# Two-layer trunk of four gated recurrent branches with feed-forward blocks

A Trainium2 kernel in Tile, and a series of changes to it. Each change is traced through the code, then its result is given.

Each of two layers runs four recurrent branches (rwkv, ssm, ret, lru), mixes them through tanh gates, and adds a feed-forward block; `finish` applies the last normalisation and stores the output. Weights arrive through `load_raw` as packs of eight 128 × 128 blocks, are split by `blocks8` into high and low parts, and are multiplied on TensorE as three products per block into PSUM tiles of tag `d`. The rwkv branch works on `C64 = 9` chunks of 64 tokens: `rwkv_inverse` builds the per-chunk matrices, and `rwkv_back` carries the state from chunk to chunk in `SU` and `S`. Between rwkv steps `fill` draws work from the generator `others`, so that the other branches and the gates interleave with the serial chunk loop. Tile pools with a fixed number of slots per tag hold the data, and the framework derives all semaphores from the tracked reads and writes.

## The inputs

The reference program's inputs, by name, type and shape:

~~~text
x: float32 [1, 512, 1024]
meta: float32 [16, 1024]
norm_mix: float32 [2, 1024]
norm_ffn: float32 [2, 1024]
w_in: float32 [2, 1024, 15632]
rwkv_mu: float32 [2, 3328]
rwkv_w2: float32 [2, 64, 1024]
rwkv_a2: float32 [2, 64, 1024]
rwkv_g2: float32 [2, 128, 1024]
rwkv_vec: float32 [2, 6, 1024]
rwkv_rk: float32 [2, 16, 64]
rwkv_v0: float32 [1, 1024]
rwkv_v1: float32 [1, 1024, 32]
rwkv_v2: float32 [1, 32, 1024]
ssm_conv_w: float32 [2, 4, 2048]
ssm_conv_b: float32 [2, 2048]
ssm_dt_bias: float32 [2, 16]
ssm_a_log: float32 [2, 16]
ssm_d: float32 [2, 16]
ssm_norm: float32 [2, 1024]
lru_conv_w: float32 [2, 4, 1024]
lru_conv_b: float32 [2, 1024]
lru_w_gate: float32 [2, 2, 8, 128, 128]
lru_b_gate: float32 [2, 2, 1024]
lru_lambda: float32 [2, 1024]
w_branch: float32 [2, 4, 1024, 1024]
w_out: float32 [2, 1024, 1024]
w_ffn_in: float32 [2, 1024, 5632]
w_ffn_out: float32 [2, 2816, 1024]
final_norm: float32 [1024]
~~~

## The kernel

This version passes the check below. Parts that the changes do not touch are left out, as marked.

~~~python
import math
from contextlib import ExitStack
import numpy as np
import concourse.bacc as bacc
import concourse.bass as bass
import concourse.tile as tile
from concourse import mybir
from concourse.bass_utils import run_bass_kernel_spmd
F32 = mybir.dt.float32
F32R = mybir.dt.float32r
AF = mybir.ActivationFunctionType
ALU = mybir.AluOpType
PSUM = bass.MemoryType.PSUM
MUL, ADD, SUB, MIN, MAX = ALU.mult, ALU.add, ALU.subtract, ALU.min, ALU.max
DEPTH = 2
D = 1024
NT = 8
T = 528
H2 = 264
META = 16
FH = 2816
NF = FH // 128
C64 = 9
PAD = 48
TP = T + PAD
CL = 88
NC = 6
RWKV0, SSM0, RET0, LRU0, GATE0 = 0, 3328, 6416, 9488, 11536
PCOLS = [
    ("nmix", 8), ("nffn", 8), ("fnorm", 8), ("mu", 26), ("w0", 8), ("a0", 8), ("kk", 8), ("ka", 8),
    ("lnw", 8), ("lnb", 8), ("rk", 8), ("v0", 8), ("scw", 64), ("scb", 16), ("snorm", 8), ("dsk", 8),
    ("lcw", 32), ("lcb", 8), ("lbg", 16), ("lam", 8), ("dtb", 1), ("alog", 1),
]
POFF, NPAR = {}, 0
for _n, _c in PCOLS:
    POFF[_n] = NPAR
    NPAR += _c
CCOLS = [("ident", 128), ("ones", 128), ("hb", 128), ("cent", 128), ("tri", 128), ("cau", 88),
         ("qdec", 4 * 88), ("kdec", 4 * 88), ("cdec", 4), ("cos", T), ("sin", T)]
COFF, NCST = {}, 0
for _n, _c in CCOLS:
    COFF[_n] = NCST
    NCST += _c
SOON = 1000
DENSE = 5.4
OTHERS = 8 * (2 * DENSE + 2.6) + DENSE + 4 * (6 * DENSE + 10.4) + 4 * (6 * DENSE + 14.3)
F1, F2, F3 = 48.0, 33.0, 170.0
UV = 2
GK = 2, 3, 3
NCST0 = COFF["qdec"]
def _constants():
    c = np.zeros((128, NCST), np.float32)
    def put(name, a):
        a = np.asarray(a)
        c[: a.shape[0], COFF[name]:COFF[name] + a.shape[1]] = a
    i = np.arange(128)
    blk = (i[:, None] // 64 == i[None, :] // 64).astype(np.float64)
    put("ident", np.eye(128))
    put("ones", np.ones((128, 128)))
    put("hb", blk)
    put("cent", np.eye(128) - blk / 64.0)
    li = i % 64
    strict = (li[:, None] < li[None, :64]).astype(np.float64)
    incl = (li[:, None] <= li[None, :64]).astype(np.float64)
    put("tri", np.concatenate([strict, incl], axis=1))
    j = np.arange(CL)
    put("cau", 1.0 * (j[:, None] <= j[None, :]))
    lg = np.log1p(-np.exp2(-5.0 - np.repeat(np.arange(8), 64))).reshape(4, 128)
    put("qdec", np.exp((j + 1.0) * lg[:, :, None]).transpose(1, 0, 2).reshape(128, 4 * CL))
    put("kdec", 0.125 * np.exp(-(j + 1.0) * lg[:, :, None]).transpose(1, 0, 2).reshape(128, 4 * CL))
    put("cdec", np.exp(CL * lg).T)
    f = np.power(10000.0, -np.arange(32) / 32.0)
    ang = f[:, None] * np.arange(T)[None, :]
    put("cos", np.tile(np.cos(ang), (4, 1)))
    put("sin", np.tile(np.concatenate([-np.sin(ang), np.sin(ang)]), (2, 1)))
    return c
class _Em:
    def __init__(self, ctx, tc, io):
        self.ctx, self.tc, self.nc, self.io = ctx, tc, tc.nc, io
        self.reqs = []
        self.raws, self.nraw = [], 0
        self.wq = None
        self.dq = 0
    def pool(self, name, bufs, space=None, stack=None, side=None):
        kw = {} if space is None else {"space": space}
        if side:
            kw["side"] = side
        return (stack or self.ctx).enter_context(
            self.tc.tile_pool(name=name, bufs=bufs, reuse_waits="tile", **kw))
    def t(self, pool, cols, tag, bufs=None, dt=F32, parts=128):
        shape = [parts] + (list(cols) if isinstance(cols, (list, tuple)) else [cols])
        kw = {} if bufs is None else {"bufs": bufs}
        return pool.tile(shape, dt, tag=tag, name=tag, **kw)
    def soon(self):
        return self.tc.high_priority(offset=SOON)
    def setup(self):
        nc = self.nc
# ... lines 98 to 108 left out
        for i, v in enumerate(vals):
            nc.vector.memset(self.kb[:, i:i + 1], v)
            self.bias[v] = self.kb[:, i:i + 1]
    def c(self, name, rows=slice(0, 128)):
        w = dict(CCOLS)[name]
        return self.cst[rows, COFF[name]:COFF[name] + w]
    def par(self, name, j=0, n=1, rows=slice(0, 128)):
        o = POFF[name] + j
        return self.pt[rows, o:o + n]
    def load_params(self, l):
        self.pt = self.t(self.cp, NPAR, "par")
        self.nc.sync.dma_start(out=self.pt, in_=self.io["par"][l])
    def derive_params(self):
# ... lines 122 to 128 left out
        dv = self.t(self.cp, o, "pard")
        self.der = lambda name, j=0, n=1, rows=slice(0, 128): dv[rows, off[name] + j:off[name] + j + n]
        def ts(out, in_, a, b):
            nc.vector.tensor_scalar(out=out, in0=in_, scalar1=a, scalar2=b, op0=MUL, op1=ADD)
# ... lines 133 to 144 left out
        ts(self.der("nsp", 0, 8), sp, -4.0, 0.0)
        nc.scalar.activation(self.der("nA", rows=slice(0, 16)), self.par("alog", rows=slice(0, 16)), AF.Exp)
        ts(self.der("nA", rows=slice(0, 16)), self.der("nA", rows=slice(0, 16)), -1.0, 0.0)
    def softplus(self, pool, x, n, parts, tag):
        nc = self.nc
# ... lines 150 to 152 left out
        nc.scalar.activation(e, x, AF.Abs)
        nc.scalar.activation(e, e, AF.Exp, scale=-1.0)
        nc.vector.tensor_scalar(out=u, in0=e, scalar1=1.0, scalar2=None, op0=ADD)
        nc.vector.tensor_scalar(out=d, in0=u, scalar1=-1.0, scalar2=None, op0=ADD)
        nc.scalar.activation(u, u, AF.Ln)
        z = self.t(pool, n, tag + "z", bufs=1, parts=parts)
        nc.vector.tensor_scalar(out=z, in0=d, scalar1=0.0, scalar2=None, op0=ALU.is_equal)
        nc.vector.tensor_tensor(out=u, in0=u, in1=z, op=ADD)
        nc.vector.tensor_tensor(out=d, in0=d, in1=z, op=ADD)
        nc.vector.reciprocal(out=d, in_=d)
        nc.vector.tensor_tensor(out=u, in0=u, in1=d, op=MUL)
        nc.vector.tensor_tensor(out=u, in0=u, in1=e, op=MUL)
        nc.vector.scalar_tensor_tensor(out=u, in0=x, scalar=0.0, in1=u, op0=MAX, op1=ADD)
        return u
    def load_raw(self):
        raw = self.t(self.wp, [8, 128], "raw", bufs=3)
        self.nc.sync.dma_start(out=raw, in_=self.io["w"][self.nraw])
        self.nraw += 1
        self.raws.append(raw)
    def blocks8(self, reqs):
        nc = self.nc
        if not self.raws:
            self.load_raw()
        raw = self.raws.pop(0)
        self.reqs.extend(reqs + [None] * (8 - len(reqs)))
        hi = self.t(self.wp, [8, 128], "whi", bufs=3, dt=F32R)
        lo = self.t(self.wp, [8, 128], "wlo", bufs=3, dt=F32R)
        n = len(reqs)
        with self.soon():
            nc.scalar.activation(hi[:, :n], raw[:, :n], AF.Copy)
            nc.vector.tensor_tensor(out=lo[:, :n], in0=raw[:, :n], in1=hi[:, :n].bitcast(F32), op=SUB)
        return hi, lo
    def wide(self, n=T):
        ps = self.t(self.psd, [2, 512], "d")
        return ps[:, :, :H2] if n == T else ps[:, 0:1, :n]
    def bank(self, pool):
        return self.t(pool, 512, "s")
    def dense(self, src, c0, X, nk=8, tok=0, n=T, ncol=128):
        nc = self.nc
        name, idx = src
        ps = self.wide(n)
        for k0 in range(0, nk, 8):
            ks = range(k0, min(nk, k0 + 8))
            hi, lo = self.blocks8([(name, idx, k * 128, c0, ncol) for k in ks])
            for k in ks:
                for w, xi in ((hi, 0), (hi, 1), (lo, 0)):
                    xv = v2(X[k][xi][:, tok:tok + n])
                    for h in range(xv.shape[1]):
                        nc.tensor.matmul(ps[:, h], w[:, k - k0], xv[:, h],
                                         start=(k == 0 and w is hi and xi == 0), stop=(k == nk - 1 and w is lo))
        return ps
    def dense_half(self, ws, X, nk, ts):
        ps = self.t(self.psd, [2, 512], "d")[:, 0, :ts.stop - ts.start]
        for k in range(nk):
            hi, lo = ws[k // 8]
            for w, xi in ((hi, 0), (hi, 1), (lo, 0)):
                self.nc.tensor.matmul(ps, w[:, k % 8], X[k][xi][:, ts],
                                      start=(k == 0 and w is hi and xi == 0), stop=(k == nk - 1 and w is lo))
        return ps
    def split(self, x, hpool, htag, ltag, bufs=None, n=T):
        nc = self.nc
        hi = self.t(hpool, T, htag, bufs=bufs, dt=F32R)[:, :n]
        lo = self.t(hpool, T, ltag, bufs=bufs, dt=F32R)[:, :n]
        nc.scalar.activation(hi, x, AF.Copy)
        nc.vector.tensor_tensor(out=lo, in0=x, in1=hi.bitcast(F32), op=SUB)
        return hi, lo
    def halves(self, pool, pairs, use, rows=128):
        n = pairs[0][1].shape[-1]
        w = H2 if n == T else n
        for o in range(0, n, w):
            ps = self.bank(pool)[:rows, :w]
            for i, (lhsT, rhs) in enumerate(pairs):
                self.nc.tensor.matmul(ps, lhsT, rhs[:, o:o + w], start=(i == 0), stop=(i == len(pairs) - 1))
            with self.soon():
                use(ps, slice(o, o + w))
    def norm_begin(self, wname, n):
        self.nw, self.nn, self.nacc = wname, n, None
        self.U = []
    def norm_add(self, j, s, split=True, eng=None):
        nc = self.nc
        eng = eng or nc.vector
        n = self.nn
        if split:
            hi = self.t(self.hp, T, "hh", dt=F32R)[:, :n]
            lo = self.t(self.hp, T, "hl", dt=F32R)[:, :n]
            nc.scalar.activation(hi, s, AF.Copy, scale=self.par(self.nw, j))
            nc.vector.scalar_tensor_tensor(out=lo, in0=s, scalar=self.par(self.nw, j), in1=hi.bitcast(F32),
                                           op0=MUL, op1=SUB)
            self.U.append((hi, lo))
        sq = self.t(self.np, T, "nsq", bufs=3)[:, :n]
        nc.scalar.activation(sq, s, AF.Square)
        if self.nacc is not None:
            eng.tensor_tensor(out=sq, in0=self.nacc, in1=sq, op=ADD)
        self.nacc = sq
    def norm_end(self):
        r = self.nr = self.t(self.np, T, "nr")[:, :self.nn]
        with self.soon():
            self.halves(self.psm, [(self.c("ones"), self.nacc)], lambda ps, ts: self.nc.scalar.activation(
                r[:, ts], ps, AF.Ln, bias=self.bias[1e-6], scale=1.0 / D))
            self.nc.scalar.activation(r, r, AF.Exp, scale=-0.5)
    def normed(self, j, s):
        y = self.t(self.np, T, "nhn", bufs=2)[:, :self.nn]
        self.nc.vector.scalar_tensor_tensor(out=y, in0=s, scalar=self.par(self.nw, j), in1=self.nr, op0=MUL, op1=MUL)
        return y
    def conv(self, ps, p, tag, wcol, stride, bcol, j, bufs=None):
        nc = self.nc
        xc = self.t(p, T + 3, tag, bufs=bufs)
        nc.gpsimd.memset(xc[:, T:T + 3], 0.0)
        with self.soon():
            nc.scalar.activation(v2(xc[:, :T]), ps, AF.Identity, bias=self.par(bcol, j),
                                 scale=self.par(wcol, 3 * stride + j))
            for d in (1, 2, 3):
                nc.vector.scalar_tensor_tensor(out=v2(xc[:, d:d + T]), in0=ps,
                                               scalar=self.par(wcol, (3 - d) * stride + j),
                                               in1=v2(xc[:, d:d + T]), op0=MUL, op1=ADD)
        return xc[:, :T]
# ... lines 269 to 308 left out
    def ret_consts(self, p):
        n = NCST - NCST0
        self.rc = self.t(p, n, "rc", bufs=1)
        self.nc.gpsimd.dma_start(out=self.rc, in_=self.io["cst"][:, NCST0:])
    def rcc(self, name, rows=slice(0, 128)):
        o, w = COFF[name] - NCST0, dict(CCOLS)[name]
        return self.rc[rows, o:o + w]
    def rope(self, ps, p, tag, dec, j):
# ... lines 317 to 331 left out
        return r
    def transposes(self, src, use):
        nc = self.nc
        k = src.shape[0]
        for a in range(2):
            ps = self.bank(self.psm)[:CL, :3 * k]
            for c in range(3):
                o = (3 * a + c) * CL
                nc.tensor.transpose(ps[:, c * k:c * k + k], src[:, o:o + CL], self.c("ident")[:k, :k])
            with self.soon():
                use(ps, a)
    def ret(self, l, j, X, p, out):
# ... lines 344 to 366 left out
        def halfview(t, a):
            return t[:, 3 * a:3 * a + 3].rearrange("p c x -> p (c x)")
# ... lines 369 to 389 left out
        R = self.t(p, [NC, 128], "R")
# ... lines 391 to 426 left out
    def group(self, fs, after=False):
        for i, f in enumerate(fs):
            ins = f()
            ins = getattr(ins, "ins", ins)
            if i or after:
                self.tc.add_manual_dep(
                    ins, self.glast.name,
                    mybir.DependencyInfo(mybir.DependencyClass.NoSync, mybir.DependencyReason.DATA),
                    reason="accumulation groups of one bank")
            self.glast = ins
    def ssm_common(self, l, X):
        with ExitStack() as st:
            yield from self._ssm_common(l, X, self.pool("dt", 1, stack=st), self.cp)
# ... lines 440 to 478 left out
    def ssm_xbc(self, l, m, X, p, tag):
        nc = self.nc
        ps = self.dense(("w_in", l), SSM0 + 1024 + m * 128, X)
        xc = self.conv(ps, p, tag, "scw", 16, "scb", m)
        th = self.t(p, T, "M", bufs=3)
        nc.scalar.activation(th, xc, AF.Tanh, scale=0.5)
        nc.vector.scalar_tensor_tensor(out=xc, in0=th, scalar=1.0, in1=xc, op0=ADD, op1=MUL)
        return xc
    def ssm(self, l, g, X, p, out):
# ... lines 488 to 516 left out
        BT = self.t(p, [NC, 128], "BT", parts=CL)
# ... lines 518 to 527 left out
        S = self.t(p, [NC, 256], "S")
# ... lines 529 to 545 left out
        for e in range(2):
# ... lines 547 to 549 left out
            for i in range(2):
                acb = self.t(p, T, "acb")
                nc.gpsimd.dma_start(out=acb, in_=self.acd[h0 + i:h0 + i + 1].broadcast_to([128, T]))
                M = self.t(p, T, "M", bufs=3, parts=CL)
# ... lines 554 to 625 left out
        def normed():
            self.X = [self.split(self.normed(j, S[j]), self.hp, "hh", "hl") for j in range(NT)]
            self.r = None
# ... lines 629 to 647 left out
    def rwkv_front(self, l, j, p, q):
# ... lines 649 to 651 left out
        V = slice(PAD, TP)
# ... lines 653 to 668 left out
        E = self.t(q, [C64, 65], "E")
# ... lines 670 to 694 left out
        AR = self.t(q, [C64, 3, 64], "AR", bufs=2)
        bk = self.t(q, [C64, 3, 64], "bk")
        def c3(x):
            return x.rearrange("p (c x) -> p c x", c=C64)
# ... lines 699 to 706 left out
        if l == 0:
            v = self.shift(self.dense(src, RWKV0 + 2048 + j * 128, self.X), p, "v", 16 + j, PAD)
            nc.gpsimd.dma_start(out=self.vfd[j], in_=v[:, V])
        else:
            v = self.t(p, TP + 1, "v")[:, :TP]
            nc.gpsimd.memset(v[:, :PAD], 0.0)
# ... lines 713 to 715 left out
            thv = tha
            self.halves(m, [(sw[0:32, 1], self.t32)], lambda ps, ts: nc.scalar.activation(
                thv[:, ts], ps, AF.Tanh, bias=self.der("hv0", j), scale=0.5))
            nc.vector.tensor_tensor(out=vd, in0=vd, in1=v[:, V], op=SUB)
            nc.vector.scalar_tensor_tensor(out=vd, in0=thv, scalar=1.0, in1=vd, op0=ADD, op1=MUL)
            nc.vector.scalar_tensor_tensor(out=v[:, V], in0=vd, scalar=0.5, in1=v[:, V], op0=MUL, op1=ADD)
        bv = self.t(q, T, "bv", bufs=2)
        vv = v[:, V]
        self.halves(m, [(self.c("hb"), tmp)], lambda ps, ts: nc.vector.scalar_tensor_tensor(
            out=bv[:, ts], in0=ps, scalar=0.5, in1=vv[:, ts], op0=MUL, op1=MUL))
        return g2, AR, bk, Pc, v, bv
    def rwkv_inverse(self, l, j, fr, p, q):
        nc = self.nc
        g2, AR, bk, P, v, bv = fr
        lo, hi = slice(0, 64), slice(64, 128)
        Xm = self.t(q, [C64, 64], "Xm")
        MR = self.t(q, [C64, 2, 64], "MR")
        strict = self.c("tri")[:, :64].unsqueeze(1)
        incl = self.c("tri")[:, 64:].unsqueeze(1)
        blocks = [slice(b, b + 32) for b in range(0, 128, 32)]
        for c0 in range(0, C64, 3):
            cs = slice(c0, c0 + 3)
            for own, opp, h in ((lo, hi, 0), (hi, lo, 1)):
                ps = self.bank(self.psr)[:, :384].rearrange("p (c s x) -> p c s x", c=3, s=2)
                for c in range(c0, c0 + 3):
                    nc.tensor.matmul(ps[:, c - c0], bk[own, c, h:h + 2].rearrange("p s x -> p (s x)"),
                                     AR[own, c, h:h + 2], start=True, stop=True)
                b0, b1 = blocks[2 * h:2 * h + 2]
                nc.vector.tensor_tensor(out=Xm[b1, cs, :32], in0=ps[b1, :, h, 32:],
                                        in1=strict[b1, :, 32:].broadcast_to([32, 3, 32]), op=MUL)
                nc.vector.tensor_tensor(out=Xm[b0, cs], in0=ps[b0, :, h], in1=strict[b0].broadcast_to([32, 3, 64]),
                                        op=MUL)
                nc.vector.tensor_tensor(out=MR[:, cs, h], in0=ps[:, :, 1 - h], in1=incl.broadcast_to([128, 3, 64]),
                                        op=MUL)
                nc.vector.tensor_tensor(out=AR[opp, cs, 2 * h], in0=ps[opp, :, h],
                                        in1=strict[opp].broadcast_to([64, 3, 64]), op=MUL)
        BK = self.t(q, [C64, 2, 64], "BK")
        for c0, n in ((0, 5), (5, 4)):
            for rows, h in ((lo, 0), (hi, 1)):
                ps = self.bank(self.psr).rearrange("p (c x) -> p c x", c=8)
                for c in range(c0, c0 + n):
                    nc.tensor.transpose(ps[:, c - c0], bk[rows, c, h:h + 2].rearrange("p s x -> p (s x)"),
                                        self.c("ident", rows)[:, rows])
                nc.scalar.activation(BK[:, c0:c0 + n, h], ps[:, :n], AF.Copy)
        SU = self.t(q, [C64, 2, 64], "SU")
        nc.gpsimd.memset(SU[lo, 0, 0], 0.0)
        nc.gpsimd.memset(SU[hi, 0, 1], 0.0)
        for c0 in range(0, C64, 8):
            n = min(8, C64 - c0)
            ps = self.bank(self.psr).rearrange("p (c x) -> p c x", c=8)
            for c in range(c0, c0 + n):
                for rows, opp in ((lo, hi), (hi, lo)):
                    nc.tensor.matmul(ps[opp, c - c0], v[rows, c * 64:c * 64 + 64], self.c("cent", rows)[:, rows],
                                     start=True, stop=True)
            nc.scalar.activation(SU[hi, c0:c0 + n, 0], ps[hi, :n], AF.Copy)
            nc.scalar.activation(SU[lo, c0:c0 + n, 1], ps[lo, :n], AF.Copy)
        i = self.ninv
        self.ninv += 1
        xd = self.tc.dram_tile([C64, 128, 32], F32, name=f"xd{i}")
        nd = self.tc.dram_tile([C64, 128, 32], F32, name=f"nd{i}")
        nc.gpsimd.dma_start(out=xd.rearrange("c r t -> r c t"), in_=Xm[:, :, :32])
        nl = 4 * C64
        Xl = self.t(q, 1056, "Xl", parts=nl)
        Nl = self.t(q, 2 * TP, "NS", parts=nl)
# ... lines 780 to 783 left out
        for a in range(31, 0, -1):
            w = 32 - a
            pr = self.t(q, 288, "sm", bufs=2, parts=nl)[:, :a * w].rearrange("p (i t) -> p i t", i=a)
            nc.vector.tensor_tensor(out=pr, in0=X3[:, :a, a:a + 1].broadcast_to([nl, a, w]),
                                    in1=N3[:, a:a + 1, a:].broadcast_to([nl, a, w]), op=MUL)
            nc.vector.tensor_tensor(out=N3[:, :a, a:], in0=N3[:, :a, a:], in1=pr, op=ADD)
        nc.gpsimd.dma_start(out=nd.rearrange("c (g i) t -> (c g) (i t)", g=4), in_=Nl[:, :1024])
        NS = self.t(q, 2 * TP, "NS").rearrange("p (a c x) -> p a c x", a=2, c=C64)
        for h in range(2):
            b0, b1 = blocks[2 * h:2 * h + 2]
            nc.gpsimd.memset(NS[b1, 0, :, :32], 0.0)
            nc.gpsimd.dma_start(out=NS[b0, 0, :, :32], in_=nd[:, b0].rearrange("c r t -> r c t"))
            nc.gpsimd.dma_start(out=NS[b1, 0, :, 32:], in_=nd[:, b1].rearrange("c r t -> r c t"))
        return Xm, MR, BK, SU, NS
    def rwkv_back(self, l, j, fr, iv, p, q):
        nc = self.nc
        g2, AR, bk, P, v, bv = fr
        Xm, MR, BK, SU, NS = iv
        lo, hi = slice(0, 64), slice(64, 128)
        blocks = [slice(b, b + 32) for b in range(0, 128, 32)]
        N, S = NS[:, 0], NS[:, 1]
        NTr, G1 = (self.t(q, [C64, 32], "sm", bufs=2) for _ in range(2))
        nc.vector.transpose(NTr, N[:, :, :32])
        def bank():
            return self.bank(self.psr)[:, :C64 * 32].rearrange("p (c x) -> p c x", c=C64)
        ps = bank()
        for h in range(2):
            b0, b1 = blocks[2 * h:2 * h + 2]
            for c in range(C64):
                nc.tensor.matmul(ps[b1, c], Xm[b0, c, 32:], NTr[b0, c], start=True, stop=True)
            nc.scalar.activation(G1[b1], ps[b1], AF.Copy)
        ps = bank()
        for h in range(2):
            b0, b1 = blocks[2 * h:2 * h + 2]
            for c in range(C64):
                nc.tensor.matmul(ps[b0, c], G1[b1, c], N[b1, c, 32:], start=True, stop=True)
            nc.scalar.activation(N[b0, :, 32:], ps[b0], AF.Copy)
        nc.gpsimd.memset(S[:, 0], 0.0)
        halves = ((lo, 0, 0), (hi, 1, 2))
        for c in range(C64):
            ps = self.bank(self.psr)[:, :64]
            for rows, h, s in halves:
                nc.tensor.matmul(ps[rows], AR[:, c, s], SU[:, c, h], start=True, stop=True)
            G = self.t(q, 64, "G", bufs=2)
            nc.vector.tensor_copy(G, ps)
            ps = self.bank(self.psr)[:, :64]
            for rows, h, s in halves:
                nc.tensor.matmul(ps[rows], N[rows, c], G[rows], start=True, stop=True)
            nc.vector.tensor_copy(SU[lo, c, 0], ps[lo])
            nc.scalar.activation(SU[hi, c, 1], ps[hi], AF.Copy)
            if c == C64 - 1:
                break
            Pc = P[:, c:c + 1]
            if c:
                PS_ = self.t(q, 64, "PS_", bufs=2)
                nc.gpsimd.tensor_scalar(out=PS_, in0=S[:, c], scalar1=Pc, scalar2=None, op0=MUL)
            ps = self.bank(self.psr)[:, :64]
            for rows, h, s in halves:
                nc.tensor.matmul(ps[rows], BK[:, c, h], SU[:, c, h], start=True, stop=True)
            for rows, h in ((lo, 0), (hi, 1)):
                if c:
                    nc.vector.scalar_tensor_tensor(out=SU[rows, c + 1, h], in0=ps[rows], scalar=Pc[rows],
                                                   in1=PS_[rows], op0=MUL, op1=ADD)
                else:
                    nc.vector.tensor_scalar(out=SU[rows, c + 1, h], in0=ps[rows], scalar1=Pc[rows], scalar2=None,
                                            op0=MUL)
                nc.gpsimd.tensor_copy(S[rows, c + 1], SU[rows, c + 1, h])
        y = self.t(p, T, "wy")
        y2 = self.t(p, T, "wy2")
        for c0, c1 in ((0, 8), (8, 9)):
            ps = self.bank(self.psr)
            for rows, h, s in halves:
                for c in range(c0, c1):
                    o = ps[rows, (c - c0) * 64:(c - c0) * 64 + 64]
                    fs = [lambda: nc.tensor.matmul(o, SU[:, c, h], MR[:, c, h], start=(c == 0), stop=True)]
                    if c:
                        fs.insert(0, lambda: nc.tensor.matmul(o, S[rows, c], AR[rows, c, 1], start=True, stop=False))
                    self.group(fs, after=c > c0)
            a = max(c0 * 64, PAD)
            src = ps[:, a - c0 * 64:(c1 - c0) * 64]
            nc.vector.tensor_copy(y[:, a - PAD:c1 * 64 - PAD], src)
            nc.scalar.activation(y2[:, a - PAD:c1 * 64 - PAD], src, AF.Square)
        return y, y2, bv, g2
    def rwkv_finish(self, j, back):
        nc = self.nc
        y, y2, bv, g2 = back
        self.halves(self.psr, [(self.c("hb"), y2)], lambda ps, ts: nc.scalar.activation(
            y2[:, ts], ps, AF.Ln, bias=self.bias[64e-5], scale=1.0 / 64))
        nc.scalar.activation(y2, y2, AF.Exp, scale=-0.5)
        nc.vector.tensor_tensor(out=y, in0=y, in1=y2, op=MUL)
        nc.vector.scalar_tensor_tensor(out=y, in0=y, scalar=self.par("lnw", j), in1=bv, op0=MUL, op1=ADD)
        self.halves(self.psr, [(g2, self.sg)], lambda ps, ts: nc.vector.scalar_tensor_tensor(
            out=y[:, ts], in0=y[:, ts], scalar=self.par("lnb", j), in1=ps, op0=ADD, op1=MUL))
        return y
    def spill(self, name, j, y):
        d = self.tc.dram_tile([128, y.shape[-1]], F32, name=f"{name}{self.l}_{j}")
        self.nc.gpsimd.dma_start(out=d, in_=y)
        return d
    def gate(self, l, b, m, X, tp, tok, n):
        nc = self.nc
        pg = self.dense(("w_in", l), GATE0 + b * D + m * 128, X, tok=tok, n=n)
        th = self.t(tp, T, "gth")[:, :n]
        with self.soon():
            nc.scalar.activation(v2(th), pg, AF.Tanh, scale=0.5)
            return self.spill(f"g{b}", m, th)
    def branch(self, l, b, Yd, Gd, X, M, tp, yp, tok, n):
        nc = self.nc
        Y = []
        for d in Yd:
            y = self.t(yp, T, "yraw", bufs=3)[:, :n]
            nc.gpsimd.dma_start(out=y, in_=d[:, tok:])
            Y.append(self.split(y, yp, "yh", "yl", n=n))
        for m in range(NT):
            th = self.t(tp, T, "gth")[:, :n]
# ... lines 898 to 910 left out
    def others(self, l, X, G, tg, tok, n, YB, YC, YD):
        gates = iter([(b, m) for b in (3, 2, 0, 1) for m in range(NT)])
        def gate(k):
            for _ in range(k):
                b, m = next(gates, (None, None))
                if b is not None:
                    G[b][m] = self.gate(l, b, m, X, tg, tok, n)
                    yield DENSE
        def pool(name):
            self.st2.close()
            self.st2 = ExitStack()
            self.p2 = self.pool(name, 1, stack=self.st2)
        self.st2 = ExitStack()
        pool("lru")
        for j in range(8):
            yield from self.lru(l, j, X, self.p2, YD)
            yield from gate(GK[0])
        self.st2.close()
        yield from self.ssm_common(l, X)
        pool("ret")
        self.ret_consts(self.p2)
        for j in range(4):
            yield from self.ret(l, j, X, self.p2, YC)
            yield from gate(GK[1])
        pool("ssm")
        for g in range(4):
            yield from self.ssm(l, g, X, self.p2, YB)
            yield from gate(GK[2])
    def layer(self, l, S, sst, sd):
        nc = self.nc
        self.l = l
        last = l == DEPTH - 1
        tok = META if last else 0
        n = T - tok
        YA, YB, YC, YD = [], [], [], []
        G = [[None] * NT for _ in range(4)]
        with ExitStack() as st:
            p = self.pool("rwkvp", 1, stack=st, side="right")
            q = self.pool("rwkvq", 1, stack=st, side="right")
            self.rwkv_common(l, S, p)
            fr = self.rwkv_front(l, 0, p, q)
            X = self.X
            sst.close()
            gst = ExitStack()
            tg = self.pool("gates", 1, stack=gst)
            work = self.others(l, X, G, tg, tok, n, YB, YC, YD)
            left, slots = OTHERS + DENSE * min(32, 8 * GK[0] + 4 * GK[1] + 4 * GK[2]), [w for _ in range(NT) for w in (F1, F2)]
            slots[-1] = F3
            def fill():
                nonlocal left
                goal = left * (1 - slots[0] / sum(slots)) if slots else -1e9
                del slots[:1]
                while left > goal:
                    c = next(work, None)
                    if c is None:
                        break
                    left -= c
            for j in range(NT):
                iv = self.rwkv_inverse(l, j, fr, p, q)
                fill()
                bk = self.rwkv_back(l, j, fr, iv, p, q)
                YA.append(self.spill("ya", j, self.rwkv_finish(j, bk)))
                if j + 1 < NT:
                    fr = self.rwkv_front(l, j + 1, p, q)
                fill()
        fill()
        self.st2.close()
        gst.close()
        M = [None] * NT
        yst = ExitStack()
        yp = self.pool("y", 8, stack=yst, side="right")
        tp = self.pool("gate", 3, stack=yst, side="right")
        self.ap = self.pool("acc", 8, stack=yst, side="right")
        for b, y in ((3, YD), (2, YC)):
            for _ in self.branch(l, b, y, G[b], X, M, tp, yp, tok, n):
                pass
        for b, y in ((0, YA), (1, YB)):
            for _ in self.branch(l, b, y, G[b], X, M, tp, yp, tok, n):
                pass
        MX = [self.split(M[m], self.hp, "hh", "hl", n=n) for m in range(NT)]
        yst.close()
        S2 = []
        sst = self.stream()
        with ExitStack() as st:
            p = self.pool("res", 3, stack=st)
            self.norm_begin("nffn", n)
            for m in range(NT):
# ... lines 998 to 1000 left out
                o = self.t(self.sp, T, "acc")[:, :n]
                with self.soon():
                    nc.vector.scalar_tensor_tensor(out=v2(o), in0=ps, scalar=0.5, in1=v2(s), op0=MUL, op1=ADD)
                S2.append(o)
                self.norm_add(m, o)
            self.norm_end()
        with ExitStack() as st:
            p = self.pool("ffn", 22, stack=st)
            X, r = self.U, self.nr
            Fx = []
            for f in range(NF):
                pg = self.dense(("w_ffn_in", l), f * 128, X, n=n)
                g = self.t(p, T, "fg", bufs=2)[:, :n]
# ... lines 1014 to 1019 left out
                nc.vector.tensor_tensor(out=v2(th), in0=pu, in1=v2(th), op=MUL)
                Fx.append(self.split(th, p, "fh", "fl", n=n))
            if last:
                self.norm_begin("fnorm", n)
            else:
                self.load_params(l + 1)
                self.derive_params()
                self.norm_begin("nmix", n)
            for m in range(NT):
                if last and m == NT - 1:
                    self.finish(l, Fx, S2, n)
                    break
                ps = self.dense(("w_ffn_out", l), m * 128, Fx, nk=NF, n=n)
                with self.soon():
                    nc.vector.scalar_tensor_tensor(out=v2(S2[m]), in0=ps, scalar=0.5, in1=v2(S2[m]),
                                                   op0=MUL, op1=ADD)
                self.norm_add(m, S2[m], split=not last)
                if not last:
                    nc.gpsimd.dma_start(out=self.sd1[m], in_=S2[m])
            if not last:
                self.norm_end()
        return S2, sst
    def finish(self, l, Fx, S2, n):
        nc = self.nc
        j, w = NT - 1, n // 2
        ws = [self.blocks8([("w_ffn_out", l, k * 128, j * 128, 128) for k in range(k0, min(NF, k0 + 8))])
              for k0 in range(0, NF, 8)]
        tss = [slice(h * w, (h + 1) * w) for h in range(2)]
        pss = [self.dense_half(ws, Fx, NF, ts) for ts in tss]
        pool = (0, 2, 4)
        for i in pool:
            nc.gpsimd.tensor_scalar(out=S2[i], in0=S2[i], scalar1=self.par(self.nw, i), scalar2=None, op0=MUL)
        for ts, ps in zip(tss, pss):
            with self.soon():
                s = S2[j][:, ts]
                nc.vector.scalar_tensor_tensor(out=s, in0=ps, scalar=0.5, in1=s, op0=MUL, op1=ADD)
                sq = self.t(self.np, w, "fsq", bufs=2)
                nc.scalar.activation(sq, s, AF.Square)
                pr = self.bank(self.psm)[:, :w]
                nc.tensor.matmul(pr, self.c("ones"), self.nacc[:, ts], start=True, stop=False)
                nc.tensor.matmul(pr, self.c("ones"), sq, start=False, stop=True)
                r = self.t(self.np, w, "fr", bufs=2)
                nc.scalar.activation(r, pr, AF.Sqrt, bias=self.bias[1e-6], scale=1.0 / D)
                nc.vector.reciprocal(out=r, in_=r)
            for i in range(NT):
                y = S2[i][:, ts]
                if i in pool:
                    nc.gpsimd.tensor_tensor(out=y, in0=y, in1=r, op=MUL)
                else:
                    nc.vector.scalar_tensor_tensor(out=y, in0=y, scalar=self.par(self.nw, i), in1=r, op0=MUL, op1=MUL)
                (nc.sync if i % 2 else nc.scalar).dma_start(out=self.io["out"][i][:, ts], in_=y)
    def stream(self):
        sst = ExitStack()
        self.sp = self.pool("s", 8, stack=sst)
        self.np = self.pool("norm", 1, stack=sst)
        return sst
    def trunk(self):
        nc = self.nc
        self.setup()
        self.ninv = 0
        S = []
        sst = self.stream()
        self.load_params(0)
        self.norm_begin("nmix", T)
        for j in range(NT):
            s = self.t(self.sp, T, "acc")
            nc.sync.dma_start(out=s, in_=self.io["s0"][j])
            S.append(s)
            if j == 2:
                self.load_raw()
# ... lines 1090 to 1092 left out
        self.derive_params()
        sd = [self.io["s0"][j] for j in range(NT)]
        self.sd1 = [self.tc.dram_tile([128, T], F32, name=f"sd{j}") for j in range(NT)]
        for l in range(DEPTH):
# ... lines 1097 to 1099 left out
def v2(ap):
    return ap.rearrange("p (h t) -> p h t", h=2 if ap.shape[-1] == T else 1)
NBLK = DEPTH * (122 * 8 + 8 + 256 + 64 + 44 * 8 + 24 * 8)
def _params(a):
    par = np.zeros((DEPTH, 128, NPAR), np.float32)
    def put(l, name, v):
        v = v.reshape(-1, 128).T
        par[l, :, POFF[name]:POFF[name] + v.shape[1]] = v
# ... lines 1108 to 1128 left out
def _pack(a, reqs):
    w = np.zeros((NBLK // 8, 128, 8, 128), np.float32)
    for i, r in enumerate(reqs):
        if r is not None:
            name, idx, k0, c0, n = r
            w[i // 8, :, i % 8, :n] = a[name][idx][k0:k0 + 128, c0:c0 + n]
    return w
def kernel(**inputs):
# ... lines 1137 to 1152 left out
    io = {k: nc.dram_tensor(k, v.shape, F32, kind="ExternalInput").ap() for k, v in arrays.items()}
    io["w"] = nc.dram_tensor("w", (NBLK // 8, 128, 8, 128), F32, kind="ExternalInput").ap()
    io["out"] = nc.dram_tensor("out", (NT, 128, T - META), F32, kind="ExternalOutput").ap()
# ... lines 1156 to 1165 left out
~~~

## The check

Each version is built for the chip and then run in the instruction-level simulator with its race detector on. The run must end, and the outputs must be finite and agree with the reference within bounds. A version can fail by a data race (a PSUM bank conflict among them), a semaphore race, a deadlock, NaN or inf, wrong values, a read of memory that it has not written, or a refusal by the build. The simulator fills memory that was never written with NaN and refuses most reads of bytes that still belong to an earlier tile. Tile gives a tile its slot at its first write; tiles of one tag take their slots in the order in which the code first writes them, while other ready work may be reordered; a deadlock over slots is found when the kernel is built.

## Change 1, to the kernel above

~~~diff
--- before.py
+++ after.py
@@ -41,12 +41,13 @@
 for _n, _c in CCOLS:
     COFF[_n] = NCST
     NCST += _c
-SOON = 1000
+SOON = 1500
 DENSE = 5.4
 OTHERS = 8 * (2 * DENSE + 2.6) + DENSE + 4 * (6 * DENSE + 10.4) + 4 * (6 * DENSE + 14.3)
-F1, F2, F3 = 48.0, 33.0, 170.0
-UV = 2
-GK = 2, 3, 3
+F1, F2, F3 = 42.0, 30.0, 130.0
+UV = 1
+FIN = 0
+GK = 1, 3, 3
 NCST0 = COFF["qdec"]
 def _constants():
     c = np.zeros((128, NCST), np.float32)
@@ -165,7 +166,7 @@
         nc.vector.scalar_tensor_tensor(out=u, in0=x, scalar=0.0, in1=u, op0=MAX, op1=ADD)
         return u
     def load_raw(self):
-        raw = self.t(self.wp, [8, 128], "raw", bufs=3)
+        raw = self.t(self.wp, [8, 128], "raw", bufs=2)
         self.nc.sync.dma_start(out=raw, in_=self.io["w"][self.nraw])
         self.nraw += 1
         self.raws.append(raw)
@@ -201,14 +202,18 @@
                         nc.tensor.matmul(ps[:, h], w[:, k - k0], xv[:, h],
                                          start=(k == 0 and w is hi and xi == 0), stop=(k == nk - 1 and w is lo))
         return ps
-    def dense_half(self, ws, X, nk, ts):
-        ps = self.t(self.psd, [2, 512], "d")[:, 0, :ts.stop - ts.start]
-        for k in range(nk):
-            hi, lo = ws[k // 8]
-            for w, xi in ((hi, 0), (hi, 1), (lo, 0)):
-                self.nc.tensor.matmul(ps, w[:, k % 8], X[k][xi][:, ts],
-                                      start=(k == 0 and w is hi and xi == 0), stop=(k == nk - 1 and w is lo))
-        return ps
+    def dense_halves(self, src, c0, X, nk, n):
+        ws = [self.blocks8([(*src, k * 128, c0, 128) for k in range(k0, min(nk, k0 + 8))]) for k0 in range(0, nk, 8)]
+        out = []
+        for h in range(2):
+            ps = self.t(self.psd, [2, 512], "d")[:, 0, :n // 2]
+            out.append(ps)
+            for k in range(nk):
+                hi, lo = ws[k // 8]
+                for w, xi in ((hi, 0), (hi, 1), (lo, 0)):
+                    self.nc.tensor.matmul(ps, w[:, k % 8], X[k][xi][:, h * n // 2:(h + 1) * n // 2],
+                                          start=(k == 0 and w is hi and xi == 0), stop=(k == nk - 1 and w is lo))
+        return out
     def split(self, x, hpool, htag, ltag, bufs=None, n=T):
         nc = self.nc
         hi = self.t(hpool, T, htag, bufs=bufs, dt=F32R)[:, :n]
@@ -967,12 +972,17 @@
                     left -= c
             for j in range(NT):
                 iv = self.rwkv_inverse(l, j, fr, p, q)
+                if j and FIN:
+                    YA.append(self.spill("ya", j - 1, self.rwkv_finish(j - 1, bk)))
                 fill()
                 bk = self.rwkv_back(l, j, fr, iv, p, q)
-                YA.append(self.spill("ya", j, self.rwkv_finish(j, bk)))
+                if not FIN:
+                    YA.append(self.spill("ya", j, self.rwkv_finish(j, bk)))
                 if j + 1 < NT:
                     fr = self.rwkv_front(l, j + 1, p, q)
                 fill()
+            if FIN:
+                YA.append(self.spill("ya", NT - 1, self.rwkv_finish(NT - 1, bk)))
         fill()
         self.st2.close()
         gst.close()
@@ -1041,33 +1051,30 @@
         return S2, sst
     def finish(self, l, Fx, S2, n):
         nc = self.nc
-        j, w = NT - 1, n // 2
-        ws = [self.blocks8([("w_ffn_out", l, k * 128, j * 128, 128) for k in range(k0, min(NF, k0 + 8))])
-              for k0 in range(0, NF, 8)]
-        tss = [slice(h * w, (h + 1) * w) for h in range(2)]
-        pss = [self.dense_half(ws, Fx, NF, ts) for ts in tss]
-        pool = (0, 2, 4)
-        for i in pool:
-            nc.gpsimd.tensor_scalar(out=S2[i], in0=S2[i], scalar1=self.par(self.nw, i), scalar2=None, op0=MUL)
-        for ts, ps in zip(tss, pss):
-            with self.soon():
-                s = S2[j][:, ts]
-                nc.vector.scalar_tensor_tensor(out=s, in0=ps, scalar=0.5, in1=s, op0=MUL, op1=ADD)
-                sq = self.t(self.np, w, "fsq", bufs=2)
-                nc.scalar.activation(sq, s, AF.Square)
-                pr = self.bank(self.psm)[:, :w]
-                nc.tensor.matmul(pr, self.c("ones"), self.nacc[:, ts], start=True, stop=False)
-                nc.tensor.matmul(pr, self.c("ones"), sq, start=False, stop=True)
-                r = self.t(self.np, w, "fr", bufs=2)
-                nc.scalar.activation(r, pr, AF.Sqrt, bias=self.bias[1e-6], scale=1.0 / D)
-                nc.vector.reciprocal(out=r, in_=r)
-            for i in range(NT):
-                y = S2[i][:, ts]
-                if i in pool:
-                    nc.gpsimd.tensor_tensor(out=y, in0=y, in1=r, op=MUL)
+        ps = self.dense_halves(("w_ffn_out", l), (NT - 1) * 128, Fx, NF, n)
+        w = n // 2
+        for j in range(1, NT, 3):
+            nc.gpsimd.tensor_scalar(out=S2[j], in0=S2[j], scalar1=self.par(self.nw, j), scalar2=None, op0=MUL)
+        s = S2[NT - 1]
+        for h in range(2):
+            ts = slice(h * w, (h + 1) * w)
+            nc.vector.scalar_tensor_tensor(out=s[:, ts], in0=ps[h], scalar=0.5, in1=s[:, ts], op0=MUL, op1=ADD)
+            sq = self.t(self.np, w, "fsq", bufs=2)
+            nc.scalar.activation(sq, s[:, ts], AF.Square)
+            pr = self.bank(self.psm)[:, :w]
+            nc.tensor.matmul(pr, self.c("ones"), self.nacc[:, ts], start=True, stop=False)
+            nc.tensor.matmul(pr, self.c("ones"), sq, start=False, stop=True)
+            r = self.t(self.np, w, "fr", bufs=2)
+            nc.scalar.activation(r, pr, AF.Ln, bias=self.bias[1e-6], scale=1.0 / D)
+            nc.scalar.activation(r, r, AF.Exp, scale=-0.5)
+            for j in range(NT):
+                y = self.t(self.np, w, "fy", bufs=8)
+                if j % 3 == 1:
+                    nc.gpsimd.tensor_tensor(out=y, in0=S2[j][:, ts], in1=r, op=MUL)
                 else:
-                    nc.vector.scalar_tensor_tensor(out=y, in0=y, scalar=self.par(self.nw, i), in1=r, op0=MUL, op1=MUL)
-                (nc.sync if i % 2 else nc.scalar).dma_start(out=self.io["out"][i][:, ts], in_=y)
+                    nc.vector.scalar_tensor_tensor(out=y, in0=S2[j][:, ts], scalar=self.par(self.nw, j), in1=r,
+                                                   op0=MUL, op1=MUL)
+                (nc.sync if j % 2 else nc.scalar).dma_start(out=self.io["out"][j][:, ts], in_=y)
     def stream(self):
         sst = ExitStack()
         self.sp = self.pool("s", 8, stack=sst)
~~~

The change retunes scheduling constants, gives `raw` two buffers, adds a disabled `FIN` path, and rewrites `finish` around `dense_halves`, early gpsimd weighting of some `S2` tiles and separate `fy` output tiles. Two things are to be checked: whether two `raw` slots suffice for the weight loads issued ahead of `blocks8`, and whether `S2[NT - 1]` is squared as the unweighted residual sum and its output weighted exactly once.

`blocks8` pops one `raw` per call and reads it twice, in the `activation` that writes `hi` and the `tensor_tensor` that writes `lo`. With `bufs=2` the load of pack k + 2 waits for those two reads of pack k, and neither read needs a later `raw`. For `nk` of 22 `dense_halves` holds three pairs, which fill the three `whi` and three `wlo` slots. Two `raw` slots suffice.

The loop `for j in range(1, NT, 3)` visits 1, 4 and 7, and 7 is `NT - 1`. Tiles 1 and 4 are final when gpsimd multiplies them by `self.par(self.nw, j)`, but `S2[7]` still lacks its feed-forward term. The later `scalar_tensor_tensor` reads `in1=s[:, ts]` and forms 0.5·ps + w·x.

`sq` squares that mixed sum, and `pr` adds it to `self.nacc`, which holds seven unweighted squares. `r` is therefore wrong, and all eight `y` tiles are multiplied by it. For tile 7 the branch `j % 3 == 1` applies `r` alone, so its ps term also stays unweighted. The output is wrong in every feature tile.

Verdict: it gives wrong values.

Result: the version gave wrong values.

~~~text
output 0 (1, 512, 1024): relative error 8.471e-01 (under 2e-2 is asked for); farthest at (0, 165, 612): -17.339141845703125 for -110.0694808959961
~~~

## Change 2, to the kernel above

~~~diff
--- before.py
+++ after.py
@@ -749,6 +749,9 @@
                                         op=MUL)
                 nc.vector.tensor_tensor(out=AR[opp, cs, 2 * h], in0=ps[opp, :, h],
                                         in1=strict[opp].broadcast_to([64, 3, 64]), op=MUL)
+        for rows, h in ((lo, 0), (hi, 1)):
+            b = bk[rows, :, h:h + 2].rearrange("p c s x -> p c (s x)")
+            nc.gpsimd.tensor_tensor(out=b, in0=b, in1=P[rows].unsqueeze(2).broadcast_to([64, C64, 128]), op=MUL)
         BK = self.t(q, [C64, 2, 64], "BK")
         for c0, n in ((0, 5), (5, 4)):
             for rows, h in ((lo, 0), (hi, 1)):
@@ -822,31 +825,26 @@
         halves = ((lo, 0, 0), (hi, 1, 2))
         for c in range(C64):
             ps = self.bank(self.psr)[:, :64]
-            for rows, h, s in halves:
-                nc.tensor.matmul(ps[rows], AR[:, c, s], SU[:, c, h], start=True, stop=True)
+            self.group([lambda rows=rows, h=h, s=s: nc.tensor.matmul(ps[rows], AR[:, c, s], SU[:, c, h], start=True, stop=True)
+                        for rows, h, s in halves[::-1]])
             G = self.t(q, 64, "G", bufs=2)
             nc.vector.tensor_copy(G, ps)
             ps = self.bank(self.psr)[:, :64]
             for rows, h, s in halves:
                 nc.tensor.matmul(ps[rows], N[rows, c], G[rows], start=True, stop=True)
             nc.vector.tensor_copy(SU[lo, c, 0], ps[lo])
-            nc.scalar.activation(SU[hi, c, 1], ps[hi], AF.Copy)
+            nc.vector.tensor_copy(SU[hi, c, 1], ps[hi])
             if c == C64 - 1:
                 break
-            Pc = P[:, c:c + 1]
-            if c:
-                PS_ = self.t(q, 64, "PS_", bufs=2)
-                nc.gpsimd.tensor_scalar(out=PS_, in0=S[:, c], scalar1=Pc, scalar2=None, op0=MUL)
             ps = self.bank(self.psr)[:, :64]
-            for rows, h, s in halves:
-                nc.tensor.matmul(ps[rows], BK[:, c, h], SU[:, c, h], start=True, stop=True)
+            self.group([lambda rows=rows, h=h, s=s: nc.tensor.matmul(ps[rows], BK[:, c, h], SU[:, c, h], start=True, stop=True)
+                        for rows, h, s in halves[::-1]])
             for rows, h in ((lo, 0), (hi, 1)):
                 if c:
-                    nc.vector.scalar_tensor_tensor(out=SU[rows, c + 1, h], in0=ps[rows], scalar=Pc[rows],
-                                                   in1=PS_[rows], op0=MUL, op1=ADD)
+                    nc.vector.scalar_tensor_tensor(out=SU[rows, c + 1, h], in0=S[rows, c], scalar=P[rows, c:c + 1],
+                                                   in1=ps[rows], op0=MUL, op1=ADD)
                 else:
-                    nc.vector.tensor_scalar(out=SU[rows, c + 1, h], in0=ps[rows], scalar1=Pc[rows], scalar2=None,
-                                            op0=MUL)
+                    nc.vector.tensor_copy(SU[rows, c + 1, h], ps[rows])
                 nc.gpsimd.tensor_copy(S[rows, c + 1], SU[rows, c + 1, h])
         y = self.t(p, T, "wy")
         y2 = self.t(p, T, "wy2")
~~~

The change multiplies two of the three `bk` slots per partition half by `P` on gpsimd before the `BK` transposes, drops `PS_`, rewrites the state update, and orders two matmul pairs with `group`. Two things are to be checked: whether the scaled slots of `bk` are written and are exactly those transposed into `BK`, and whether `SU[rows, c + 1, h]` receives each term scaled by `P` once.

For `(lo, 0)` the multiply covers slots 0 and 1 of `bk` on partitions 0–63, for `(hi, 1)` slots 1 and 2 on partitions 64–127. The matmuls above it, unchanged from the passing kernel, read exactly `bk[own, c, h:h + 2]`, so these slots are written. Tracked dependences put the multiply after those matmuls and before the transposes. The transposes read `bk[rows, c, h:h + 2]` for the same two pairs, so `BK` holds scaled values only, while `Xm`, `MR` and `AR` come from unscaled ones.

Partition p of `bk` becomes column p mod 64 of `BK[:, c, h]`, and as the stationary operand that column yields row p of `ps`. `ps[rows]` is thus already P times the product. For `c` of 1 to 7 the update forms `S[rows, c]` × `P[rows, c:c + 1]` + `ps[rows]`, one factor on each term. At `c == 0` the old state is zero, so the plain copy of `ps[rows]` is the whole decayed state.

Each grouped pair writes `ps[hi]` and `ps[lo]`, disjoint partitions, with `start=True, stop=True`, so its order changes no value.

Verdict: it passes the check.

Result: the version passed the check.

## Change 3, on top of change 2

~~~diff
--- before.py
+++ after.py
@@ -814,19 +814,19 @@
             b0, b1 = blocks[2 * h:2 * h + 2]
             for c in range(C64):
                 nc.tensor.matmul(ps[b1, c], Xm[b0, c, 32:], NTr[b0, c], start=True, stop=True)
-            nc.scalar.activation(G1[b1], ps[b1], AF.Copy)
+            nc.vector.tensor_copy(G1[b1], ps[b1])
         ps = bank()
         for h in range(2):
             b0, b1 = blocks[2 * h:2 * h + 2]
             for c in range(C64):
                 nc.tensor.matmul(ps[b0, c], G1[b1, c], N[b1, c, 32:], start=True, stop=True)
-            nc.scalar.activation(N[b0, :, 32:], ps[b0], AF.Copy)
+            nc.vector.tensor_copy(N[b0, :, 32:], ps[b0])
         nc.gpsimd.memset(S[:, 0], 0.0)
         halves = ((lo, 0, 0), (hi, 1, 2))
         for c in range(C64):
             ps = self.bank(self.psr)[:, :64]
-            self.group([lambda rows=rows, h=h, s=s: nc.tensor.matmul(ps[rows], AR[:, c, s], SU[:, c, h], start=True, stop=True)
-                        for rows, h, s in halves[::-1]])
+            for rows, h, s in halves:
+                nc.tensor.matmul(ps[rows], AR[:, c, s], SU[:, c, h], start=True, stop=True)
             G = self.t(q, 64, "G", bufs=2)
             nc.vector.tensor_copy(G, ps)
             ps = self.bank(self.psr)[:, :64]
~~~

The change moves the copies into `G1[b1]` and `N[b0, :, 32:]` to the vector engine and issues the `AR` matmul pair in a plain loop, lower rows first, without `group`. Two things are to be checked: whether the two `AR` matmuls give the same `ps` in whichever order they run, and whether `G1` and `N` are complete before the matmuls that read them.

In the `AR` pair the `lo` matmul writes `ps[lo]` from `AR[:, c, 0]` and `SU[:, c, 0]`, and the `hi` matmul writes `ps[hi]` from `AR[:, c, 2]` and `SU[:, c, 1]`. Each has `start=True, stop=True`, and the outputs lie in quadrants 0–1 and 2–3. By the Trainium skill's PSUM page a start clears bits only in the quadrants written, so neither order disturbs the other half. `G` reads all of `ps` and depends on both. No later `group` call needs the dropped pair: the `BK` call sets `self.glast` with its own first matmul, and in the output loop `after` is false at `c0`.

Nine matmuls fill `ps[b1]` before `nc.vector.tensor_copy(G1[b1], ps[b1])` reads it, and the second loop's matmuls read `G1[b1, c]` behind that write. Likewise nine fill `ps[b0]` before the copy into `N[b0, :, 32:]`, and the chunk loop's `N[rows, c]` overlaps that write and waits for it. `NTr` and `G1` hold the two `sm` slots, so neither displaces the other. Both copies move fp32 unchanged.

Verdict: it passes the check.

Result: the version passed the check.

## Change 4, to the kernel above

~~~diff
--- before.py
+++ after.py
@@ -749,6 +749,9 @@
                                         op=MUL)
                 nc.vector.tensor_tensor(out=AR[opp, cs, 2 * h], in0=ps[opp, :, h],
                                         in1=strict[opp].broadcast_to([64, 3, 64]), op=MUL)
+        for rows, h in ((lo, 0), (hi, 1)):
+            b = bk[rows, :, h:h + 2].rearrange("p c s x -> p c (s x)")
+            nc.gpsimd.tensor_tensor(out=b, in0=b, in1=P[rows].unsqueeze(2).broadcast_to([64, C64, 128]), op=MUL)
         BK = self.t(q, [C64, 2, 64], "BK")
         for c0, n in ((0, 5), (5, 4)):
             for rows, h in ((lo, 0), (hi, 1)):
@@ -822,8 +825,8 @@
         halves = ((lo, 0, 0), (hi, 1, 2))
         for c in range(C64):
             ps = self.bank(self.psr)[:, :64]
-            for rows, h, s in halves:
-                nc.tensor.matmul(ps[rows], AR[:, c, s], SU[:, c, h], start=True, stop=True)
+            self.group([lambda rows=rows, h=h, s=s: nc.tensor.matmul(ps[rows], AR[:, c, s], SU[:, c, h], start=True, stop=True)
+                        for rows, h, s in halves[::-1]])
             G = self.t(q, 64, "G", bufs=2)
             nc.vector.tensor_copy(G, ps)
             ps = self.bank(self.psr)[:, :64]
~~~

The change multiplies the used slots of `bk` by `P` on gpsimd before the `BK` transposes, and orders the `AR` matmul pair with `group`, upper rows first. Two things are to be checked: whether the `AR` pair fills both halves of `ps` before `G` copies it, and whether the product of `BK` and `SU` carries `P` exactly once when it reaches `SU[rows, c + 1, h]`.

The grouped `AR` pair writes `ps[hi]` first and then `ps[lo]`, each as a single matmul with `start=True, stop=True` on its own 64 partitions. The lambdas bind `rows`, `h` and `s` as defaults and run before `ps` is rebound. `nc.vector.tensor_copy(G, ps)` reads all 128 partitions and so waits for both. This place holds.

The new multiply scales `bk[rows, :, h:h + 2]` by `P[rows]`, and the transposes carry those same slots into `BK`. Partition p of `bk` becomes column p mod 64 of `BK[:, c, h]`, so row p of the product in `ps` already carries P. The update lines are untouched. For `c` of 1 to 7, `scalar_tensor_tensor` multiplies `ps[rows]` by `Pc[rows]` again and adds `PS_`, which is `S[:, c]` times P once. At `c == 0`, `tensor_scalar` also multiplies by `Pc[rows]`.

Each chunk's new contribution therefore enters `SU[rows, c + 1, h]` and `S[rows, c + 1]` with P squared, while the old state decays by P. All eight updates repeat this, the output matmuls read `S[rows, c]`, and the result is finite but wrong.

Verdict: it gives wrong values.

Result: the version gave wrong values.

~~~text
output 0 (1, 512, 1024): relative error 6.479e-02 (under 2e-2 is asked for); farthest at (0, 192, 382): -17.764875411987305 for -30.744243621826172
~~~
